# A change to a kernel

A Trainium2 kernel in Tile for eight cores. Each change is traced through the code before it is run; then its result is given, and at the end why.

## The inputs

From the reference program:

~~~python
D_MODEL = 1024
BATCH = 1
SEQ = 2048
DEPTH = 1
CONV_CH = D_MODEL // 2
CONV_K = 31
CONV_GROUPS = 8
POOL_CH = D_MODEL // 2
POOL_WINDOWS = (2, 4, 8, 16)
N_POOL_GROUPS = len(POOL_WINDOWS)
POOL_GROUP_CH = POOL_CH // N_POOL_GROUPS
POOL_GROUP_OUT = D_MODEL // N_POOL_GROUPS
N_BRANCH = 2
COL_A_VAL = CONV_CH
COL_A_GATE = 2 * CONV_CH
COL_POOL = 2 * CONV_CH + POOL_CH
COL_GATE_A = COL_POOL + D_MODEL
IN_COLS = COL_POOL + N_BRANCH * D_MODEL
D_FF = ((8 * D_MODEL // 3 + 127) // 128) * 128
FFN_K = 3
ALPHA = (2.0 * DEPTH) ** 0.25
BETA = (8.0 * DEPTH) ** -0.25
LN_EPS = 1e-5
N_MOD = 6
kernel_name = "hybrid_conformer_pool_deepnorm_adaln_block"
_drawn_inputs = setup_float32
def setup_float32(seed: int = 0) -> dict:
    key = jax.random.key(0)
    ks = jax.random.split(key, 24)
    f32 = jnp.float32
    L = DEPTH
    def nrm(k, shape, scale):
        return jax.random.normal(k, shape, f32) * scale
    def gain(k, shape):
        return 1.0 + 0.05 * jax.random.normal(k, shape, f32)
    return {
        "x": jax.random.normal(ks[0], (BATCH, SEQ, D_MODEL), f32),
        "c": jax.random.normal(ks[1], (BATCH, D_MODEL), f32),
        "w_ada": nrm(ks[2], (L, D_MODEL, N_MOD * D_MODEL), 0.5 * D_MODEL ** -0.5),
        "b_ada": nrm(ks[3], (L, N_MOD * D_MODEL), 0.02),
        "w_in": nrm(ks[4], (L, D_MODEL, IN_COLS), D_MODEL ** -0.5),
        "w_dw_a": nrm(ks[5], (L, CONV_K, CONV_CH), CONV_K ** -0.5),
        "b_dw_a": nrm(ks[6], (L, CONV_CH), 0.02),
        "ln_a_g": gain(ks[7], (L, CONV_CH)),
        "ln_a_b": nrm(ks[8], (L, CONV_CH), 0.02),
        "w_pw_a": nrm(ks[9], (L, CONV_CH, D_MODEL), BETA * CONV_CH ** -0.5),
        "w_pool": nrm(ks[10], (L, N_POOL_GROUPS, POOL_GROUP_CH, POOL_GROUP_OUT), BETA * POOL_GROUP_CH ** -0.5),
        "pool_scale": gain(ks[11], (L, D_MODEL)),
        "w_out": nrm(ks[12], (L, D_MODEL, D_MODEL), BETA * D_MODEL ** -0.5),
        "ln1_g": gain(ks[13], (L, D_MODEL)),
        "ln1_b": nrm(ks[14], (L, D_MODEL), 0.02),
        "w_up": nrm(ks[15], (L, D_MODEL, 2 * D_FF), BETA * D_MODEL ** -0.5),
        "w_dw_f": nrm(ks[16], (L, FFN_K, 2 * D_FF), FFN_K ** -0.5),
        "b_dw_f": nrm(ks[17], (L, 2 * D_FF), 0.02),
        "w_down": nrm(ks[18], (L, D_FF, D_MODEL), BETA * D_FF ** -0.5),
        "ln2_g": gain(ks[19], (L, D_MODEL)),
        "ln2_b": nrm(ks[20], (L, D_MODEL), 0.02),
    }
def setup_float32(seed=0):
    import zlib
    import numpy as np
    out = dict(_drawn_inputs(seed))
    spreads = {}
    factors = {'b_ada': 8.0,
     'b_dw_a': 8.0,
     'ln_a_g': 33.883,
     'ln_a_b': 64.0,
     'pool_scale': 24.919,
     'ln1_b': 2.865,
     'b_dw_f': 28.287,
     'ln2_b': 2.95}
    for name, (base, spread) in spreads.items():
        noise = np.random.default_rng([zlib.crc32(name.encode()), seed]).standard_normal(out[name].shape)
        drawn = base * np.exp(spread * noise) if base else spread * noise
        out[name] = __import__('jax').numpy.asarray(drawn.astype(out[name].dtype))
    for name, factor in factors.items():
        out[name] = (out[name] * factor).astype(out[name].dtype)
    return out
def setup_inputs():
    return {k: jnp.asarray(v).astype(jnp.bfloat16) for k, v in setup_float32(0).items()}
~~~

## The kernel

This version passes the check below. Lines that stand in the diff are not repeated here, as marked.

~~~python
# ... lines 1 to 5 stand in the diff
BF = mybir.dt.bfloat16
F32 = mybir.dt.float32
AF = mybir.ActivationFunctionType
OP = mybir.AluOpType
ALPHA = 2.0 ** 0.25
EPS = 1e-5
NT = 256
HALO = 32
T = NT + HALO
# ... lines 15 to 20 stand in the diff
    bf = ml_dtypes.bfloat16
    ident = np.eye(128, dtype=np.float32)
    i4 = np.zeros((128, 32), np.float32)
    for p in range(128):
        i4[p, p % 32] = 1
    esel = np.zeros((128, 32), np.float32)
    for s in range(4):
        for q in range(8):
            j = 30 - 4 * q - s
            if j >= 0:
                esel[j, s * 8 + q] = 0.5
    shared = np.concatenate([ident, i4, esel], axis=1).astype(bf)
    g = np.zeros((128, 256), np.float32)
    for p in range(128):
        for m in range(128):
# ... lines 36 to 42 stand in the diff
        if r > 0:
            for j in range(2):
                per[r, 2 * (r - 1) + j, 1 + j] = 1.0
        for gi, w in enumerate((2, 4, 8, 16)):
            for t in range(16):
                per[r, :, 3 + gi * 16 + t] = w / min(t + 1, w) if r == 0 else 1.0
    return shared, per, fid
def kernel(tc, ins, outs):
    nc = tc.nc
    out = outs[0]
    shared_np, per_np, fid_np = consts()
    shared_d = nc.inline_tensor(shared_np, name="c_shared")
    per_d = nc.inline_tensor(per_np, name="c_per")
    fid_d = nc.inline_tensor(fid_np, name="c_fid")
    x = ins["x"]
    SYNC = mybir.DependencyInfo(mybir.DependencyClass.Sync, mybir.DependencyReason.DATA)
    def after(later, earlier):
        tc.add_manual_dep(later.ins, earlier.ins.name, SYNC, reason="queue depth")
    with tc.sbuf_pool(name="w", bufs=10) as wp, tc.sbuf_pool(name="k", bufs=1) as kp, \
            tc.sbuf_pool(name="d", bufs=2) as dp, tc.sbuf_pool(name="b", bufs=2) as bp, \
            tc.psum_pool(name="ps", bufs=8) as pp, tc.manual_schedule():
        def bank(shape, dt=F32, name="bank"):
            return pp.tile(shape, dt, tag="bank", name=name)
        c_sb = kp.tile([128, 8], BF, name="c_sb")
        nc.scalar.dma_start(out=c_sb[:], in_=ins["c"][0, :].rearrange("(p j) -> p j", j=8))
        csh = kp.tile([128, 192], BF, name="csh")
        nc.scalar.dma_start(out=csh[:], in_=shared_d[:, :])
        nc.scalar.preload_act_table_set("gelu_apprx_tanh_and_others")
        pid = nc.sync.partition_id()
        xt = kp.tile([128, 3, D], BF, name="xt")
        nc.sync.dma_start(out=xt[:, 0, :], in_=x[0, bass.ds(pid * 256, 128), :])
        wa1 = kp.tile([128, 8, 256], BF, name="wa1")
        nc.sync.dma_start(out=wa1[:], in_=ins["w_ada"][0, :, bass.ds(pid * 256, 256)].rearrange("(p j) n -> p j n", j=8))
        ba = kp.tile([128, 6], BF, name="ba")
        nc.sync.dma_start(out=ba[:, 0:2], in_=ins["b_ada"][0, bass.ds(pid * 256, 256)].rearrange("(p b) -> p b", b=2))
        nc.sync.dma_start(out=xt[:, 1, :], in_=x[0, bass.ds(pid * 256 + 128, 128), :])
        nc.sync.dma_start(out=xt[0:32, 2, :], in_=x[0, bass.ds((pid + 7) % 8 * 256 + 224, 32), :])
        wdw = kp.tile([31, 512], BF, name="wdw")
        nc.sync.dma_start(out=wdw[:], in_=ins["w_dw_a"][0])
        nc.sync.dma_start(out=ba[:, 2:6], in_=ins["b_ada"][0, bass.ds(2048 + pid * 512, 512)].rearrange("(p b) -> p b", b=4))
        ident = csh[:, 0:128]
        i4 = csh[:, 128:160]
        esel = csh[:, 160:192]
        mhalf = kp.tile([128, 4], F32, name="mhalf")
        nc.vector.memset(mhalf[:], -0.5)
        ones_b = kp.tile([128, 1], BF, name="ones_b")
        nc.vector.memset(ones_b[:], 1.0)
        th_c = kp.tile([128, 8], F32, name="th_c")
        nc.scalar.activation(th_c[:], c_sb[:], AF.Tanh, scale=0.5)
        sc_f = kp.tile([128, 8], F32, name="sc_f")
        nc.vector.scalar_tensor_tensor(sc_f[:], th_c[:], 1.0, c_sb[:], OP.add, OP.mult)
        sc = kp.tile([128, 8], BF, name="sc")
        nc.vector.tensor_scalar(sc[:], sc_f[:], 0.5, None, OP.mult)
        def stats(src, n, st, mv):
            for h in range(2):
                nc.vector.bn_stats(st[0:n, h, :], src[h])
            nc.vector.bn_aggr(mv, st[0:n].rearrange("p h f -> p (h f)"))
        st = kp.tile([128, 3, 2, 6], F32, name="st")
        mv = kp.tile([128, 3, 2], F32, name="mv")
        rs = kp.tile([128, 4], F32, name="rs")
        ve = kp.tile([128, 4], F32, name="ve")
        xh = kp.tile([128, 3, D], BF, name="xh", tag="xh")
        def xstats(i):
            n = 128 if i < 2 else 32
            stats([xt[0:n, i, 0:512], xt[0:n, i, 512:1024]], n, st[:, i], mv[0:n, i, :])
            nc.vector.tensor_scalar(ve[0:n, i:i + 1], mv[0:n, i, 1:2], EPS, None, OP.add)
        def xpow(i):
            n = 128 if i < 2 else 32
            nc.gpsimd.tensor_tensor(rs[0:n, i:i + 1], ve[0:n, i:i + 1], mhalf[0:n, 0:1], OP.pow)
        def xnorm(i):
            n = 128 if i < 2 else 32
            nc.vector.tensor_scalar(xh[0:n, i, :], xt[0:n, i, :], mv[0:n, i, 0:1], rs[0:n, i:i + 1], OP.subtract, OP.mult)
        def matvec(wa, nb, boff, name):
            ps = bank([128, nb], name=f"ps_{name}")
            wv_ = wa.rearrange("p j (m b) -> p j b m", b=nb)
            for b in range(nb):
                for j in range(8):
                    nc.tensor.matmul(ps[:, b:b + 1], wv_[:, j, b, :], sc[:, j:j + 1], start=j == 0, stop=j == 7)
            mine = kp.tile([128, nb], F32, name=f"mine_{name}")
            last = nc.vector.tensor_tensor(mine[:], ps[:], ba[:, boff:boff + nb], OP.add)
            return mine, last
        def gather(mine, nb, name):
            every = kp.tile([128, 8, nb], F32, name=f"every_{name}")
            with tc.collective(replica_groups=GROUPS, shared_outs=[every[:]], sems=1) as cc:
# ... lines 127 to 132 stand in the diff
        ev1 = gather(mine1, 2, "m1")
        xnorm(0)
        queue = []
        def stream(out_, in_, gate=None, depth=3):
            d = nc.sync.dma_start(out=out_, in_=in_)
            if gate is not None:
                after(d, gate)
            if len(queue) >= depth:
                after(d, queue[-depth])
            queue.append(d)
        def wpiece(name):
            return wp.tile([128, 4096], BF, tag="w", name=name)
        w_in = ins["w_in"][0].rearrange("(r p b) n -> p r b n", p=128, b=2)
        def kview(t, nk, n):
            return t.rearrange("p (k n) -> p k n", k=nk, n=n)
        wvg = []
        for i in range(2):
            t = wpiece(f"wvg{i}")
            tv = t[:].rearrange("p (h r b n) -> p h r b n", h=2, r=4, b=2)
            for h in range(2):
                for b in range(2):
                    stream(tv[:, h, :, b], w_in[:, :, b, 512 * h + 256 * i:512 * h + 256 * i + 256],
                           gate=mine1_done if not queue else None, depth=5)
            wvg.append(t[:].rearrange("p (h k n) -> p h k n", h=2, k=8))
        wa2 = wpiece("wa2")
        stream(wa2[:].rearrange("p (k n) -> p k n", k=8),
               ins["w_ada"][0, :, bass.ds(2048 + pid * 512, 512)].rearrange("(p j) n -> p j n", j=8), depth=2)
        cper = kp.tile([128, 67], F32, name="cper")
        nc.sync.dma_start(out=cper[:], in_=per_d[bass.ds(pid, 1), :, :].rearrange("o p f -> (o p) f"))
        mask = cper[:, 0:1]
        wcol = {}
        for i, name in enumerate(("wp", "ga0", "ga1", "gb0", "gb1")):
            t = wpiece(name)
            c0 = 1024 + 512 * i
            for b in range(2):
                stream(t[:].rearrange("p (r b n) -> p r b n", r=4, b=2)[:, :, b], w_in[:, :, b, c0:c0 + 512], depth=4)
            wcol[name] = t[:].rearrange("p (k n) -> p k n", k=8)
            if i == 0:
                va = kp.tile([12, 128], BF, name="va")
                for q, n in enumerate(("b_dw_a", "ln_a_g", "ln_a_b")):
                    nc.sync.dma_start(out=va[4 * q:4 * q + 4, :], in_=ins[n][0].rearrange("(k p) -> k p", p=128))
        rows = {}
        def row(n):
            rows[n] = kp.tile([128, D], BF, name=f"row_{n}")
            nc.sync.dma_start(out=rows[n][:], in_=ins[n][0:1, :].partition_broadcast(128))
# ... lines 178 to 229 stand in the diff
                nc.tensor.matmul(psw[32 * s:32 * s + 32, g, :], wdw[:, 32 * g:32 * g + 32], esel[0:31, 8 * s:8 * s + 8],
                                 start=True, stop=True, tile_position=(0, 32 * s), skip_group_check=True)
        wv = kp.tile([128, 16, 8], BF, name="wv")
        nc.scalar.copy(wv[:], psw[:])
        wd_t = bp.tile([128, 4096], BF, tag="big", name="wd")
        wd = wd_t[:].rearrange("p (g q c) -> p g q c", g=16, q=8)
        nc.gpsimd.tensor_tensor(wd.rearrange("p g q c -> p (g q) c"),
                                i4.unsqueeze(1).broadcast_to([128, 128, 32]),
                                wv[:].rearrange("p g q -> p (g q)").unsqueeze(2).broadcast_to([128, 128, 32]), OP.mult)
        hT = kp.tile([128, 8, T], BF, name="hT", tag="hT")
        xv = xh[:].rearrange("p i (r c b) -> p i r b c", r=4, b=2)
        pxs = []
        for k2 in range(4):
# ... lines 243 to 255 stand in the diff
        def proj(w, t0, n, ps):
            for k in range(8):
                nc.tensor.matmul(ps, w[:, k, :], hT[:, k, t0:t0 + n], start=k == 0, stop=k == 7)
        ya = kp.tile([128, 4, T], BF, name="ya")
        for c in range(4):
            w = wvg[c // 2]
            c0 = (c % 2) * 128
            pg = bank([128, T], name="pg")
            proj(w[:, 1, :, c0:c0 + 128], 0, T, pg[:])
            pv = bank([128, T], name="pv")
            proj(w[:, 0, :, c0:c0 + 128], 0, T, pv[:])
            tg = dp.tile([128, T], BF, name="tg")
            nc.scalar.activation(tg[:], pg[:], AF.Tanh, scale=0.5)
            nc.vector.scalar_tensor_tensor(ya[:, c, :], tg[:], 1.0, pv[:], OP.add, OP.mult)
        mine2, _ = matvec(wa2[:].rearrange("p (k n) -> p k n", k=8), 4, 2, "m2")
        ev2 = gather(mine2, 4, "m2")
        nc.vector.tensor_scalar(ya[:, :, 0:HALO], ya[:, :, 0:HALO], mask, None, OP.mult)
        R = kp.tile([128, 4, 4, T], BF, name="R", tag="f")
# ... lines 274 to 282 stand in the diff
            proj(wcol["wp"][:, :, 128 * c:128 * c + 128], 0, T, pu[:])
            nc.scalar.copy(u[:, c, :], pu[:])
        nc.gpsimd.tensor_tensor(u[:, :, 0:HALO], u[:, :, 0:HALO],
                                mask.unsqueeze(2).broadcast_to([128, 4, HALO]), OP.mult)
        cur = u
        for lev in range(4):
            sh = 1 << lev
            lo = (2 << lev) - 1
            nxt = sA if lev % 2 == 0 else sB
            nc.gpsimd.tensor_tensor(nxt[:, lev:4, lo:T], cur[:, lev:4, lo:T], cur[:, lev:4, lo - sh:T - sh], OP.add)
# ... lines 293 to 305 stand in the diff
        vaT = kp.tile([128, 12], F32, name="vaT")
        nc.scalar.copy(vaT[:], psv[:])
        hga = kp.tile([128, 8], F32, name="hga")
        nc.vector.tensor_scalar(hga[:], vaT[:, 4:12], 0.5, None, OP.mult)
        y = kp.tile([128, 2, 4, NT], BF, name="y", tag="y")
        for k in range(4):
            ps = bank([128, NT], name="pconv")
            for q in range(8):
                for g in range(4):
                    nc.tensor.matmul(ps[32 * g:32 * g + 32, :], wd[:, 4 * k + g, q, :],
                                     R[:, k, g, HALO - 4 * q:HALO - 4 * q + NT], start=q == 0, stop=q == 7,
                                     tile_position=(0, 32 * g), skip_group_check=True)
            nc.scalar.activation(y[:, 0, k, :], ps[:], AF.Identity, bias=vaT[:, k:k + 1])
            nc.scalar.activation(y[:, 1, k, :], ps[:], AF.Square, bias=vaT[:, k:k + 1])
        pl = kp.tile([128, 4, NT], BF, name="pl")
        for g in range(4):
# ... lines 322 to 328 stand in the diff
        sc2p = kp.tile([128, 8], F32, name="sc2p")
        nc.vector.tensor_scalar(sc2p[:], ev2[:, 16:24], 1.0, None, OP.add)
# ... lines 331 to 347 stand in the diff
                for k in range(4):
                    nc.tensor.matmul(pst[:, i, j:j + 1], y[:, j, k, 128 * i:128 * i + 128], ones_b[:], start=k == 0, stop=k == 3)
        sst = kp.tile([128, 2, 2], F32, name="sst")
        nc.vector.tensor_scalar(sst[:], pst[:], 1.0 / 512, None, OP.mult)
        m2t = kp.tile([128, 2], F32, name="m2t")
        nc.vector.tensor_tensor(m2t[:], sst[:, :, 0], sst[:, :, 0], OP.mult)
# ... lines 354 to 387 stand in the diff
            ts = slice(128 * i, 128 * i + 128)
            for m in range(0, 8, 2):
                pb = bank([128, 2, 128], name="pb")
                pa = bank([128, 2, 128], name="pa")
                for mm in range(2):
                    nc.tensor.matmul(pb[:, mm, :], wpl[:, m // 2, mm * 128:mm * 128 + 128], pl[:, m // 2, ts], start=True, stop=True)
                for mm in range(2):
                    for k in range(4):
                        nc.tensor.matmul(pa[:, mm, :], wpwv[:, k, 128 * (m + mm):128 * (m + mm) + 128], ya2[:, k, ts], start=k == 0, stop=k == 3)
                mb = dp.tile([128, 2, 128], BF, name="mb")
                nc.vector.scalar_tensor_tensor(mb[:], tab[:, 1, m:m + 2, ts], 1.0, pb[:], OP.add, OP.mult)
                ma = dp.tile([128, 2, 128], BF, name="ma")
                nc.vector.scalar_tensor_tensor(ma[:], tab[:, 0, m:m + 2, ts], 1.0, pa[:], OP.add, OP.mult)
                nc.vector.tensor_tensor(mg[:, m:m + 2, ts], ma[:], mb[:], OP.add)
        x1 = kp.tile([128, 2, D], BF, name="x1")
        xh2 = kp.tile([128, 2, D], BF, name="xh2", tag="xh")
        h2 = kp.tile([128, 8, NT + 2], BF, name="h2")
        x2v = xh2[:].rearrange("p i (r c b) -> p i r b c", r=2, b=4)
        def outproj(i):
            pm = []
            for h in range(2):
                ps = bank([128, 512], name="pm")
                nc.tensor.matmul(ps[:], ident, xt[:, i, 512 * h:512 * h + 512], start=True, stop=False)
                for k in range(8):
                    nc.tensor.matmul(ps[:], mg[:, k, 128 * i:128 * i + 128],
                                     wo[k // 4][:, (k % 4) * 1024 + 512 * h:(k % 4) * 1024 + 512 * h + 512],
                                     start=False, stop=k == 7)
                pm.append(ps)
            return pm
        def midln(i, pm):
            s_ = dp.tile([128, 2, 2, 6], F32, name="ms")
            a_ = dp.tile([128, 2, 4], F32, name="ma_")
            stats([p[:] for p in pm], 128, s_[:, 0], a_[:, 0, 0:2])
            nc.vector.tensor_scalar(a_[:, 0, 2:3], a_[:, 0, 1:2], EPS / ALPHA ** 2, None, OP.add)
            nc.gpsimd.tensor_tensor(a_[:, 0, 3:4], a_[:, 0, 2:3], mhalf[:, 0:1], OP.pow)
            lt = [dp.tile([128, 512], F32, name="lt", tag="lt") for h in range(2)]
            for h in range(2):
                sl = slice(512 * h, 512 * h + 512)
                nc.vector.scalar_tensor_tensor(lt[h][:], pm[h][:], a_[:, 0, 0:1], rows["ln1_g"][:, sl], OP.subtract, OP.mult)
            for h in range(2):
                sl = slice(512 * h, 512 * h + 512)
                nc.vector.scalar_tensor_tensor(x1[:, i, sl], lt[h][:], a_[:, 0, 3:4], rows["ln1_b"][:, sl], OP.mult, OP.add)
                nc.vector.bn_stats(s_[:, 1, h, :], x1[:, i, sl])
            nc.vector.bn_aggr(a_[:, 1, 0:2], s_[:, 1].rearrange("p h f -> p (h f)"))
            nc.vector.tensor_scalar(a_[:, 1, 2:3], a_[:, 1, 1:2], EPS, None, OP.add)
            nc.gpsimd.tensor_tensor(a_[:, 1, 3:4], a_[:, 1, 2:3], mhalf[:, 0:1], OP.pow)
            for h in range(2):
# ... lines 435 to 456 stand in the diff
        pm0 = outproj(0)
        f = kp.tile([128, NFF, NT], BF, name="f", tag="f")
# ... lines 459 to 465 stand in the diff
            nc.tensor.transpose(psf[:, j, :], vf[:, j, :], ident[0:44, 0:44])
# ... lines 467 to 477 stand in the diff
        ph = bank([128, 8, 2], name="ph")
        halv = hal[:].rearrange("q (r c b) -> q r b c", r=2, b=4)
        for k in range(8):
            nc.tensor.matmul(ph[:, k, :], halv[:, k // 4, k % 4, :], selb[:], start=True, stop=True)
# ... lines 482 to 511 stand in the diff
            v = upchunk(j, 0)
            gl = dp.tile([128, NT], BF, name="gl")
            nc.scalar.activation(gl[:], g[:], AF.Gelu_apprx_tanh)
# ... lines 515 to 521 stand in the diff
                nc.tensor.matmul(ps[64 * h:64 * h + 64, :], ident[:, m0:m0 + 64], x1[:, i, 512 * h:512 * h + 512],
                                 start=True, stop=False, tile_position=(0, 64 * h), skip_group_check=True)
            for j in range(NFF):
                for h in range(2):
# ... lines 526 to 540 stand in the diff
            nc.gpsimd.tensor_tensor(a_[:, 7:8], a_[:, 6:7], mhalf[:, 0:1], OP.pow)
            t = dp.tile([128, 512], F32, name="lt", tag="lt")
# ... lines 543 to 558 stand in the diff
~~~

## The check

Each version is built for the chip and then run in the instruction-level simulator with its race detector on. The run must end, and the outputs must be finite and agree with the reference within bounds. A version can fail by a data race, a semaphore race, a deadlock, NaN or inf, wrong values, a read of memory that it has not written, or a refusal by the build. The simulator fills memory that was never written with NaN and refuses most reads of bytes that still belong to an earlier tile. Tile gives a tile its slot at its first write; tiles of one tag take their slots in the order in which the code first writes them, while other ready work may be reordered; a deadlock over slots is found when the kernel is built.

## Change 1, to the kernel above

~~~diff
--- before.py
+++ after.py
@@ -1,5 +1,7 @@
 import numpy as np
 import ml_dtypes
+from concourse.libnrt import ArmIdentity
+from concourse.kernels.custom_comms.operand import get_peer_info
 import concourse.bass as bass
 import concourse.tile as tile
 from concourse import mybir
@@ -15,6 +17,7 @@
 NFF = 22
 D = 1024
 GROUPS = [list(range(8))]
+BY_LOGICAL = {ArmIdentity(k, n=128).logical: ArmIdentity(k, n=128).pa for k in range(128)}
 def input_shard_spec():
     return {}
 def consts():
@@ -36,7 +39,7 @@
             if p % 64 == m % 64:
                 g[p, m] = 0.5
                 g[p, 128 + m] = 0.5 if p < 64 else -0.5
-    fid = np.concatenate([ident, g], axis=1)
+    fid = g
     per = np.zeros((8, 128, 1 + 2 + 64), np.float32)
     for r in range(8):
         per[r, :, 0] = 0.0 if r == 0 else 1.0
@@ -127,6 +130,11 @@
                 inc = cc.remote_dma_broadcast_einops(every[:], mine[:], remote_sem=cc.sems[0], repeat="R p f -> S p R f")
                 cc.wait_inc(cc.sems[0], inc, acquire=[every[:]])
             return every[:].rearrange("p r b -> p (r b)")
+        def warm(n):
+            ps = bank([128, 512], name="warm")
+            for _ in range(n):
+                nc.tensor.matmul(ps[:], ident, xt[:, 0, 0:512], start=True, stop=True)
+        warm(4)
         xstats(0)
         xpow(0)
         mine1, mine1_done = matvec(wa1[:], 2, 0, "m1")
@@ -178,52 +186,64 @@
         wpool = kp.tile([128, 4, 256], BF, name="wpool")
         nc.sync.dma_start(out=wpool[:], in_=ins["w_pool"][0].rearrange("g c d -> c g d"))
         row("pool_scale")
-        wpw = wpiece("wpw")
-        stream(wpw[:].rearrange("p (k n) -> p k n", k=4), ins["w_pw_a"][0].rearrange("(k p) n -> p k n", p=128), depth=2)
         wo = []
-        for i in range(2):
+        def load_wo(i):
             t = wpiece(f"wo{i}")
             stream(t[:].rearrange("p (k n) -> p k n", k=4),
                    ins["w_out"][0, 512 * i:512 * i + 512, :].rearrange("(k p) n -> p k n", p=128), depth=2)
             wo.append(t)
+        load_wo(0)
+        wpw = wpiece("wpw")
+        stream(wpw[:].rearrange("p (k n) -> p k n", k=4), ins["w_pw_a"][0].rearrange("(k p) n -> p k n", p=128), depth=2)
+        load_wo(1)
         row("ln1_g")
         row("ln1_b")
         vf = kp.tile([44, 4, 128], BF, name="vf")
         for j in range(3):
             nc.sync.dma_start(out=vf[:, j, :], in_=ins["w_dw_f"][0, j].rearrange("(k p) -> k p", p=128))
         nc.sync.dma_start(out=vf[:, 3, :], in_=ins["b_dw_f"][0].rearrange("(k p) -> k p", p=128))
-        fid = kp.tile([128, 384], F32, name="fid")
-        nc.sync.dma_start(out=fid[:], in_=fid_d[:, :])
-        ident_f = fid[:, 0:128]
-        wup = []
+        wup, wdn = [], []
         w_up = ins["w_up"][0].rearrange("(r p b) n -> p r b n", p=128, b=4)
-        for i in range(11):
+        def load_up(i):
             t = wpiece(f"wup{i}")
             tv = t[:].rearrange("p (h r b n) -> p h r b n", h=2, r=2, b=4)
             for h in range(2):
                 for r in range(2):
                     stream(tv[:, h, r], w_up[:, r, :, 2816 * h + 256 * i:2816 * h + 256 * i + 256], depth=7)
             wup.append(t[:].rearrange("p (h k n) -> p h k n", h=2, k=8))
-            if i == 1:
-                row2 = {}
-                for n in ("ln2_g", "ln2_b"):
-                    row2[n] = kp.tile([128, 512], BF, name=f"row_{n}")
-                    for h in range(2):
-                        nc.sync.dma_start(out=row2[n][64 * h:64 * h + 64, :],
-                                          in_=ins[n][0:1, 512 * h:512 * h + 512].partition_broadcast(64))
-        wdn = []
-        for i in range(6):
+        def load_down(i):
             t = wpiece(f"wdn{i}")
             nk = 4 if i < 5 else 2
             stream(t[:, 0:nk * 1024].rearrange("p (k n) -> p k n", k=nk),
-                   ins["w_down"][0, 512 * i:512 * i + 128 * nk, :].rearrange("(k p) n -> p k n", p=128), depth=2)
+                   ins["w_down"][0, 512 * i:512 * i + 128 * nk, :].rearrange("(k p) n -> p k n", p=128), depth=3)
             wdn.append(t)
+        load_up(0)
+        load_up(1)
+        load_down(0)
+        fid = kp.tile([128, 256], F32, name="fid")
+        nc.sync.dma_start(out=fid[:], in_=fid_d[:, :])
+        row2 = {}
+        for n in ("ln2_g", "ln2_b"):
+            row2[n] = kp.tile([128, 512], BF, name=f"row_{n}")
+            for h in range(2):
+                nc.sync.dma_start(out=row2[n][64 * h:64 * h + 64, :],
+                                  in_=ins[n][0:1, 512 * h:512 * h + 512].partition_broadcast(64))
+        load_up(2)
+        for i in range(1, 6):
+            load_down(i)
+            load_up(i + 2)
+        for i in range(8, 11):
+            load_up(i)
+        hs = kp.tile([32, 4], F32, name="hs")
+        nc.scalar.activation(xh[0:32, 2, :], xt[0:32, 2, :], AF.Identity, accum_out=hs[:, 0:1])
         xstats(1)
         xpow(1)
-        xstats(2)
+        nc.vector.tensor_scalar(hs[:, 1:2], hs[:, 0:1], -1.0 / D, None, OP.mult)
+        nc.scalar.activation(xh[0:32, 2, :], xt[0:32, 2, :], AF.Square, bias=hs[:, 1:2], accum_out=hs[:, 2:3])
+        xnorm(1)
+        nc.vector.tensor_scalar(ve[0:32, 2:3], hs[:, 2:3], 1.0 / D, EPS, OP.mult, OP.add)
         xpow(2)
-        xnorm(1)
-        xnorm(2)
+        nc.vector.tensor_scalar(xh[0:32, 2, :], xt[0:32, 2, :], hs[:, 1:2], rs[0:32, 2:3], OP.add, OP.mult)
         psw = bank([128, 16, 8], name="psw")
         for s in range(4):
             for g in range(16):
@@ -243,13 +263,15 @@
             ps = bank([128, 2, T], BF, name="ps_xT")
             pxs.append(ps)
         for i, n, o in ((0, 128, 32), (1, 128, 160), (2, 32, 0)):
+            if i == 1:
+                warm(4)
             for k in range(8):
                 nc.tensor.transpose(pxs[k // 2][:, k % 2, o:o + n], xv[0:n, i, k // 2, k % 2, :], ident[0:n, 0:n])
         sc1p = kp.tile([128, 8], F32, name="sc1p")
         nc.vector.tensor_scalar(sc1p[:], ev1[:, 8:16], 1.0, None, OP.add)
         for k in range(8):
             src = pxs[k // 2][:, k % 2, :]
-            if k % 2 == 0:
+            if k in (0, 2, 4, 5, 7):
                 nc.vector.tensor_scalar(hT[:, k, :], src, sc1p[:, k:k + 1], ev1[:, k:k + 1], OP.mult, OP.add)
             else:
                 nc.scalar.activation(hT[:, k, :], src, AF.Identity, bias=ev1[:, k:k + 1], scale=sc1p[:, k:k + 1])
@@ -274,9 +296,9 @@
         for s in range(4):
             for g in range(4):
                 nc.vector.tensor_copy(R[32 * s:32 * s + 32, :, g, s:T], ya[32 * g:32 * g + 32, :, 0:T - s])
-        u_t = kp.tile([128, 4, T], F32, name="u")
-        sA_t = kp.tile([128, 4, T], F32, name="sA")
-        sB_t = kp.tile([128, 4, T], F32, name="sB")
+        u_t = kp.tile([128, 4, T], F32, name="u", tag="t_u")
+        sA_t = kp.tile([128, 4, T], F32, name="sA", tag="t_sA")
+        sB_t = kp.tile([128, 4, T], F32, name="sB", tag="t_sB")
         u, sA, sB = u_t[:], sA_t[:], sB_t[:]
         for c in range(4):
             pu = bank([128, T], name="pu")
@@ -293,13 +315,15 @@
             cur = nxt
         tab_t = bp.tile([128, 4096], BF, tag="big", name="tab")
         tab = tab_t[:].rearrange("p (a m t) -> p a m t", a=2, m=8)
+        def gate_half(ab, i, half):
+            w = wcol[("ga0", "ga1", "gb0", "gb1")[2 * ab + half]]
+            ps = bank([128, 4, 128], name="pgate")
+            for mm in range(4):
+                proj(w[:, :, 128 * mm:128 * mm + 128], HALO + 128 * i, 128, ps[:, mm, :])
+            nc.scalar.activation(tab[:, ab, 4 * half:4 * half + 4, 128 * i:128 * i + 128], ps[:], AF.Tanh, scale=0.5)
         def gates(ab, i):
-            for half in range(2):
-                w = wcol[("ga0", "ga1", "gb0", "gb1")[2 * ab + half]]
-                ps = bank([128, 4, 128], name="pgate")
-                for mm in range(4):
-                    proj(w[:, :, 128 * mm:128 * mm + 128], HALO + 128 * i, 128, ps[:, mm, :])
-                nc.scalar.activation(tab[:, ab, 4 * half:4 * half + 4, 128 * i:128 * i + 128], ps[:], AF.Tanh, scale=0.5)
+            gate_half(ab, i, 0)
+            gate_half(ab, i, 1)
         gates(0, 1)
         psv = bank([128, 12], BF, name="psv")
         nc.tensor.transpose(psv[:], va[:], ident[0:12, 0:12])
@@ -322,7 +346,9 @@
             sw = sA if g % 2 == 0 else sB
             nc.vector.tensor_tensor(sw[:, g, HALO:HALO + 16], sw[:, g, HALO:HALO + 16], cper[:, 3 + 16 * g:19 + 16 * g], OP.mult)
             nc.vector.scalar_tensor_tensor(pl[:, g, :], sw[:, g, HALO:T], 1.0 / (2 << g), u[:, g, HALO:T], OP.mult, OP.subtract)
-        gates(1, 1)
+        wpl = kp.tile([128, 4, 256], BF, name="wpl")
+        nc.vector.scalar_tensor_tensor(wpl[:].rearrange("p g d -> p (g d)"), wpool[:].rearrange("p g d -> p (g d)"), 2.0,
+                                       rows["pool_scale"][:], OP.mult, OP.mult)
         gb = kp.tile([128, 16], BF, name="gb")
         nc.vector.tensor_scalar(gb[:, 0:8], ev2[:, 0:8], 0.25 / ALPHA, None, OP.mult)
         nc.vector.tensor_scalar(gb[:, 8:16], ev2[:, 24:32], 1.0 / ALPHA, None, OP.mult)
@@ -331,17 +357,7 @@
         sh2 = ev2[:, 8:16]
         sh2m = kp.tile([128, 8], F32, name="sh2m")
         nc.vector.tensor_scalar(sh2m[:], sh2, mask, None, OP.mult)
-        grow = kp.tile([128, 2, D], BF, name="grow")
-        for gi in range(2):
-            for r in range(2):
-                ps = bank([128, 128, 4], name="ps_g")
-                for b in range(4):
-                    k = 8 * gi + 4 * r + b
-                    nc.tensor.matmul(ps[:, :, b], gb[:, k:k + 1].broadcast_to([128, 128]), ident, start=True, stop=True)
-                nc.scalar.copy(grow[:, gi, 512 * r:512 * r + 512], ps[:].rearrange("p n b -> p (n b)"))
-        def prescale(eng, t, k0, k1, gi):
-            v = t[:, 1024 * k0:1024 * k1].rearrange("p (k n) -> p k n", n=1024)
-            eng.tensor_tensor(v, v, grow[:, gi:gi + 1, :].broadcast_to([128, k1 - k0, D]), OP.mult)
+        gate_half(1, 1, 0)
         pst = bank([128, 2, 2], name="pst")
         for i in range(2):
             for j in range(2):
@@ -354,34 +370,49 @@
         vt = kp.tile([128, 2], F32, name="vt")
         nc.vector.tensor_tensor(vt[:], sst[:, :, 1], m2t[:], OP.subtract)
         nc.vector.tensor_scalar(vt[:], vt[:], 0.0, EPS, OP.max, OP.add)
-        rr = kp.tile([128, 2, 2], F32, name="rr")
-        nc.gpsimd.tensor_tensor(rr[:, 0, :], vt[:], mhalf[:, 0:2], OP.pow)
-        nc.vector.scalar_tensor_tensor(rr[:, 1, :], sst[:, :, 0], -1.0, rr[:, 0, :], OP.mult, OP.mult)
-        wpl = kp.tile([128, 4, 256], BF, name="wpl")
-        nc.vector.scalar_tensor_tensor(wpl[:].rearrange("p g d -> p (g d)"), wpool[:].rearrange("p g d -> p (g d)"), 2.0,
-                                       rows["pool_scale"][:], OP.mult, OP.mult)
-        prescale(nc.gpsimd, wo[0], 0, 2, 0)
+        rr = kp.tile([128, 2], F32, name="rr")
+        nc.gpsimd.tensor_tensor(rr[:], vt[:], mhalf[:, 0:2], OP.pow)
+        rb = kp.tile([128, 2, 2], BF, name="rb")
+        nc.vector.scalar_tensor_tensor(rb[:, 1, :], sst[:, :, 0], -1.0, rr[:], OP.mult, OP.mult)
+        nc.vector.tensor_copy(rb[:, 0, :], rr[:])
+        grow = kp.tile([128, 2, D], BF, name="grow")
+        for gi in range(2):
+            for r in range(2):
+                ps = bank([128, 128, 4], name="ps_g")
+                for b in range(4):
+                    k = 8 * gi + 4 * r + b
+                    nc.tensor.matmul(ps[:, :, b], gb[:, k:k + 1].broadcast_to([128, 128]), ident, start=True, stop=True)
+                nc.scalar.copy(grow[:, gi, 512 * r:512 * r + 512], ps[:].rearrange("p n b -> p (n b)"))
+        def prescale(eng, t, k0, k1, gi):
+            v = t[:, 1024 * k0:1024 * k1].rearrange("p (k n) -> p k n", n=1024)
+            eng.tensor_tensor(v, v, grow[:, gi:gi + 1, :].broadcast_to([128, k1 - k0, D]), OP.mult)
+        prescale(nc.vector, wo[0], 0, 2, 0)
+        prescale(nc.vector, wo[0], 2, 4, 0)
+        gate_half(1, 1, 1)
+        prs = bank([128, 2, 2, 128], name="prs")
+        RS = kp.tile([128, 2, 2, 128], BF, name="RS")
+        for i in (1, 0):
+            for j in range(2):
+                nc.tensor.matmul(prs[:, i, j, :], rb[:, j, i:i + 1].broadcast_to([128, 128]), ident, start=True, stop=True)
+        nc.vector.tensor_copy(RS[:, 1], prs[:, 1])
+        ya2 = kp.tile([128, 4, NT], BF, name="ya2")
+        def ynorm(i):
+            ts = slice(128 * i, 128 * i + 128)
+            t1 = kp.tile([128, 4, 128], BF, name="t1", tag="t1")
+            nc.vector.tensor_tensor(t1[:], y[:, 0, :, ts], RS[:, i, 0:1, :].broadcast_to([128, 4, 128]), OP.mult)
+            nc.vector.tensor_tensor(t1[:], t1[:], RS[:, i, 1:2, :].broadcast_to([128, 4, 128]), OP.add)
+            t2 = kp.tile([128, 4, 128], BF, name="t2", tag="t2")
+            z = kp.tile([128, 4, 128], BF, name="z", tag="z")
+            for k in range(4):
+                nc.scalar.activation(t2[:, k, :], t1[:, k, :], AF.Tanh, bias=hga[:, 4 + k:5 + k], scale=hga[:, k:k + 1])
+                nc.vector.tensor_scalar(z[:, k, :], t1[:, k, :], vaT[:, 4 + k:5 + k], vaT[:, 8 + k:9 + k], OP.mult, OP.add)
+            nc.vector.scalar_tensor_tensor(ya2[:, :, ts], t2[:], 1.0, z[:], OP.add, OP.mult)
+        gate_half(0, 0, 0)
+        ynorm(1)
+        nc.vector.tensor_copy(RS[:, 0], prs[:, 0])
         prescale(nc.gpsimd, wo[1], 0, 2, 0)
-        gates(0, 0)
-        prs = bank([128, 2, NT], name="prs")
-        for j in range(2):
-            for i in range(2):
-                nc.tensor.matmul(prs[:, j, 128 * i:128 * i + 128], rr[:, j, i:i + 1].broadcast_to([128, 128]), ident_f,
-                                 start=True, stop=True)
-        RS = kp.tile([128, 2, NT], BF, name="RS")
-        nc.vector.tensor_copy(RS[:], prs[:])
-        ya2 = kp.tile([128, 4, NT], BF, name="ya2")
-        for k in range(4):
-            t1 = dp.tile([128, NT], BF, name="t1")
-            nc.vector.tensor_tensor(t1[:], y[:, 0, k, :], RS[:, 0, :], OP.mult)
-            nc.vector.tensor_tensor(t1[:], t1[:], RS[:, 1, :], OP.add)
-            t2 = dp.tile([128, NT], BF, name="t2")
-            nc.scalar.activation(t2[:], t1[:], AF.Tanh, bias=hga[:, 4 + k:5 + k], scale=hga[:, k:k + 1])
-            z = dp.tile([128, NT], BF, name="z")
-            nc.vector.tensor_scalar(z[:], t1[:], vaT[:, 4 + k:5 + k], vaT[:, 8 + k:9 + k], OP.mult, OP.add)
-            nc.vector.scalar_tensor_tensor(ya2[:, k, :], t2[:], 1.0, z[:], OP.add, OP.mult)
-        prescale(nc.vector, wo[0], 2, 4, 0)
-        prescale(nc.vector, wo[1], 2, 4, 0)
+        prescale(nc.gpsimd, wo[1], 2, 4, 0)
+        gate_half(0, 0, 1)
         mg = kp.tile([128, 8, NT], BF, name="mg")
         wpwv = wpw[:].rearrange("p (k n) -> p k n", k=4)
         def merge(i):
@@ -435,22 +466,25 @@
                 sl = slice(512 * h, 512 * h + 512)
                 nc.vector.tensor_scalar(xh2[:, i, sl], x1[:, i, sl], a_[:, 1, 0:1], a_[:, 1, 3:4], OP.subtract, OP.mult)
         def h2T(i):
-            for k2 in range(4):
-                ps = bank([128, 2, 128], BF, name="ps_h2")
-                for kk in range(2):
-                    k = 2 * k2 + kk
-                    nc.tensor.transpose(ps[:, kk, :], x2v[:, i, k // 4, k % 4, :], ident)
-                k = 2 * k2
-                dst = slice(2 + 128 * i, 130 + 128 * i)
-                nc.vector.tensor_scalar(h2[:, k, dst], ps[:, 0, :], sc2p[:, k:k + 1], sh2[:, k:k + 1], OP.mult, OP.add)
-                nc.scalar.activation(h2[:, k + 1, dst], ps[:, 1, :], AF.Identity, bias=sh2[:, k + 1:k + 2], scale=sc2p[:, k + 1:k + 2])
+            ps = bank([128, 8, 128], BF, name="ps_h2")
+            dst = slice(2 + 128 * i, 130 + 128 * i)
+            for k in range(8):
+                nc.tensor.transpose(ps[:, k, :], x2v[:, i, k // 4, k % 4, :], ident)
+            for k in range(8):
+                if k in (0, 2, 4, 5, 7):
+                    nc.vector.tensor_scalar(h2[:, k, dst], ps[:, k, :], sc2p[:, k:k + 1], sh2[:, k:k + 1], OP.mult, OP.add)
+                else:
+                    nc.scalar.activation(h2[:, k, dst], ps[:, k, :], AF.Identity, bias=sh2[:, k:k + 1], scale=sc2p[:, k:k + 1])
         merge(1)
+        ynorm(0)
         pm1 = outproj(1)
         midln(1, pm1)
         hal = kp.tile([16, D], BF, name="hal")
         with tc.collective(replica_groups=GROUPS, shared_outs=[hal[:]], sems=1) as cc:
             inc = cc.remote_dma_broadcast_einops(hal[:], xh2[126:128, 1, :], remote_sem=cc.sems[0], repeat="R p f -> S (R p) f")
             cc.wait_inc(cc.sems[0], inc, acquire=[hal[:]])
+        prescale(nc.gpsimd, wdn[0], 0, 2, 1)
+        prescale(nc.gpsimd, wdn[0], 2, 4, 1)
         gates(1, 0)
         merge(0)
         h2T(1)
@@ -459,7 +493,7 @@
         def up_mm(ps, j, h, c0, c1):
             w = wup[j // 2]
             for k in range(8):
-                nc.tensor.matmul(ps[:, c0:c1], w[:, h, k, (j % 2) * 128:(j % 2) * 128 + 128], h2[:, k, c0:c1],
+                nc.tensor.matmul(ps, w[:, h, k, (j % 2) * 128:(j % 2) * 128 + 128], h2[:, k, c0:c1],
                                  start=k == 0, stop=k == 7)
         psf = bank([128, 4, 44], BF, name="psf")
         for j in range(4):
@@ -467,11 +501,13 @@
         vfT = kp.tile([128, 4, 44], F32, name="vfT")
         nc.scalar.copy(vfT[:], psf[:])
         midln(0, pm0)
-        first = [(0, 1), (0, 0), (1, 1), (1, 0)]
-        held = {}
-        for j, h in first:
-            held[j, h] = bank([128, NT + 2], name="pup")
-            up_mm(held[j, h], j, h, 130, 258)
+        early = [(j, h) for j in range(6) for h in (1, 0)]
+        pre = [kp.tile([128, 4, T], F32, name=f"pre{i}", tag=f"t_{n}") for i, n in enumerate(("u", "sA", "sB"))]
+        upre = {jh: pre[n // 4][:, n % 4, 0:NT + 2] for n, jh in enumerate(early)}
+        for jh in early:
+            ps = bank([128, 128], name="pup1")
+            up_mm(ps[:], *jh, 130, 258)
+            nc.scalar.copy(upre[jh][:, 130:258], ps[:])
         h2T(0)
         selb = kp.tile([16, 2], BF, name="selb")
         nc.vector.tensor_copy(selb[:], cper[0:16, 1:3])
@@ -482,30 +518,38 @@
         hh = kp.tile([128, 8, 2], F32, name="hh")
         nc.vector.tensor_tensor(hh[:], ph[:], sc2p[:].unsqueeze(2).broadcast_to([128, 8, 2]), OP.mult)
         nc.vector.tensor_tensor(h2[:, :, 0:2], hh[:], sh2m[:].unsqueeze(2).broadcast_to([128, 8, 2]), OP.add)
-        for i in range(6):
+        for i in range(1, 6):
             nk = 4 if i < 5 else 2
             for k in range(0, nk, 2):
                 prescale(nc.gpsimd, wdn[i], k, k + 2, 1)
+        def early_rest(jh):
+            ps = bank([128, 130], name="pup0")
+            up_mm(ps[:], *jh, 0, 130)
+            nc.scalar.copy(upre[jh][:, 0:130], ps[:])
         def upchunk(j, h):
-            if (j, h) in held:
-                ps = held[j, h]
-                up_mm(ps, j, h, 0, 130)
+            if (j, h) in upre:
+                u_ = upre[j, h]
             else:
                 ps = bank([128, NT + 2], name="pup")
-                up_mm(ps, j, h, 0, 258)
+                up_mm(ps[:], j, h, 0, 258)
+                u_ = ps[:]
             m = 22 * h + j
             a = dp.tile([128, NT], BF, name="fa")
-            nc.scalar.activation(a[:], ps[:, 2:NT + 2], AF.Identity, bias=vfT[:, 3, m:m + 1], scale=vfT[:, 2, m:m + 1])
+            nc.scalar.activation(a[:], u_[:, 2:NT + 2], AF.Identity, bias=vfT[:, 3, m:m + 1], scale=vfT[:, 2, m:m + 1])
             b = dp.tile([128, NT], BF, name="fb")
-            nc.vector.scalar_tensor_tensor(b[:], ps[:, 1:NT + 1], vfT[:, 1, m:m + 1], a[:], OP.mult, OP.add)
+            nc.vector.scalar_tensor_tensor(b[:], u_[:, 1:NT + 1], vfT[:, 1, m:m + 1], a[:], OP.mult, OP.add)
             c = dp.tile([128, NT], BF, name=f"fc{h}")
-            nc.vector.scalar_tensor_tensor(c[:], ps[:, 0:NT], vfT[:, 0, m:m + 1], b[:], OP.mult, OP.add)
+            nc.vector.scalar_tensor_tensor(c[:], u_[:, 0:NT], vfT[:, 0, m:m + 1], b[:], OP.mult, OP.add)
             return c
+        for jh in early[:4]:
+            early_rest(jh)
         pend = None
         def finish(p):
             j, gl, v = p
             nc.vector.tensor_tensor(f[:, j, :], gl[:], v[:], OP.mult)
         for j in range(NFF):
+            for jh in early[2 * j + 4:2 * j + 6]:
+                early_rest(jh)
             g = upchunk(j, 1)
             if pend is not None:
                 finish(pend)
@@ -515,7 +559,7 @@
             pend = (j, gl, v)
         finish(pend)
         outv = out[0].rearrange("(r q m) (h d) -> q h m r d", r=8, q=4, h=2)
-        def down(q):
+        def down(q, mid=None):
             i, m0 = q // 2, 64 * (q % 2)
             ps = bank([128, 512], name="pd")
             for h in range(2):
@@ -526,15 +570,23 @@
                     o = (j % 4) * 1024 + 512 * h
                     nc.tensor.matmul(ps[64 * h:64 * h + 64, :], f[:, j, 64 * q:64 * q + 64], wdn[j // 4][:, o:o + 512],
                                      start=False, stop=j == NFF - 1, tile_position=(0, 64 * h), skip_group_check=True)
+                if j == 5 and mid is not None:
+                    mid()
             return ps
-        def endln(q, ps):
+        recs = []
+        for q in range(4):
+            rec_t = wpiece(f"rec{q}")
+            recs.append(rec_t[:].rearrange("p (r d) -> p r d", r=8))
+        def endstats(ps):
             s_ = dp.tile([128, 6], F32, name="es")
             nc.vector.bn_stats(s_[:], ps[:])
             a_ = dp.tile([128, 8], F32, name="ea")
             nc.vector.bn_aggr(a_[:, 0:2], s_[:])
+            return a_
+        def endln(q, ps, a_, cc):
             pg = bank([128, 4], name="pgm")
-            nc.tensor.matmul(pg[:, 0:2], fid[:, 128:256], a_[:, 0:2], start=True, stop=True)
-            nc.tensor.matmul(pg[:, 2:3], fid[:, 256:384], a_[:, 0:1], start=True, stop=True)
+            nc.tensor.matmul(pg[:, 0:2], fid[:, 0:128], a_[:, 0:2], start=True, stop=True)
+            nc.tensor.matmul(pg[:, 2:3], fid[:, 128:256], a_[:, 0:1], start=True, stop=True)
             nc.vector.tensor_copy(a_[:, 2:5], pg[:, 0:3])
             nc.vector.scalar_tensor_tensor(a_[:, 5:6], a_[:, 4:5], a_[:, 4:5], a_[:, 3:4], OP.mult, OP.add)
             nc.vector.tensor_scalar(a_[:, 6:7], a_[:, 5:6], EPS / ALPHA ** 2, None, OP.add)
@@ -543,16 +595,29 @@
             nc.vector.scalar_tensor_tensor(t[:], ps[:], a_[:, 2:3], row2["ln2_g"][:], OP.subtract, OP.mult)
             o = dp.tile([128, 512], BF, name="o")
             nc.vector.scalar_tensor_tensor(o[:], t[:], a_[:, 7:8], row2["ln2_b"][:], OP.mult, OP.add)
-            rec_t = wpiece(f"rec{q}")
-            rec = rec_t[:].rearrange("p (r d) -> p r d", r=8)
-            with tc.collective(replica_groups=GROUPS, shared_outs=[rec], sems=1) as cc:
-                inc = cc.remote_dma_broadcast_einops(rec, o[:], remote_sem=cc.sems[0], repeat="R p f -> S p R f")
-                cc.wait_inc(cc.sems[0], inc, acquire=[rec])
-            nc.sync.dma_start(out=outv[q, 0], in_=rec[0:64])
-            nc.scalar.dma_start(out=outv[q, 1], in_=rec[64:128])
-        prev = None
-        for q in range(4):
-            ps = down(q)
-            if prev is not None:
-                pass
-            endln(q, ps)
+            for arm in tc.SwitchCoreId([mybir.EngineType.Pool, mybir.EngineType.SP], n=128):
+                rank = arm.logical % 8
+                if rank:
+                    peer = get_peer_info(arm.pa, BY_LOGICAL[arm.logical - rank])
+                    cc.remote_dma(recs[q][:, rank, :], o[:], remote_sem=cc.sems[q], pid=peer.peer_pid,
+                                  routing_id=peer.peer_routing_id, dma_engine_mask=peer.peer_dma_mask)
+                else:
+                    if q == 0:
+                        cc.wait_entry_barrier(synchronizes=recs)
+                    inc = 0
+                    for r in range(1, 8):
+                        inc += bin(get_peer_info(BY_LOGICAL[arm.logical + r], arm.pa).peer_dma_mask).count("1")
+                    cc.wait_inc(cc.sems[q], inc, acquire=[recs[q]])
+                    for h in range(2):
+                        nc.sync.dma_start(out=outv[q, h][:, 0, :], in_=o[64 * h:64 * h + 64, :])
+                    for h in range(2):
+                        nc.sync.dma_start(out=outv[q, h][:, 1:8, :], in_=recs[q][64 * h:64 * h + 64, 1:8, :])
+        with tc.collective(replica_groups=GROUPS, shared_outs=recs, sems=4) as cc:
+            ps = down(0)
+            for q in range(4):
+                a_ = endstats(ps)
+                if q < 3:
+                    ps_n = down(q + 1, mid=lambda: endln(q, ps, a_, cc))
+                    ps = ps_n
+                else:
+                    endln(q, ps, a_, cc)
~~~

### Trace

1. Hunks in order.
   - Imports and `BY_LOGICAL`.
   - `fid = g` (256 columns).
   - `warm`: one PSUM bank per call.
   - Loads reordered on the sync queue, tag "w", 10 slots; `load_down` depth 3.
   - `hs` statistics for the halo rows.
   - `warm(4)` among the transposes; hT engine split 5/3.
   - Tags `t_u`, `t_sA`, `t_sB`, reused later by `pre`.
   - `gate_half`; `wpl` and `grow` moved; `rb` in bf16; `RS` as [128, i, j, 128]; `ynorm(i)`.
   - Prescales moved between vector and gpsimd.
   - `ps_h2`: eight transposes in one bank.
   - `early`, `upre`, `early_rest`.
   - One closing collective with four `recs`, four semaphores and core-dependent arms.

2. `warm`: does it read before its data arrive? `ident` is `csh[:, 0:128]` and `xt[:, 0, 0:512]` is filled by the second DMA that uses `pid`; both writes precede it in the code, so Tile adds the waits. Output is 512 fp32, 2 KiB, one bank. Each matmul starts and stops, and nothing reads the result. The second call sits beside four `pxs` banks and a released `psw`, within 8.

3. Halo rows. Identity with `accum_out=hs[:, 0:1]` gives the sum; `hs[:, 1:2]` = -sum/1024; Square with that bias accumulates sum((x-mean)^2) into `hs[:, 2:3]`; `ve[0:32, 2:3]` = that/1024 + EPS. `xpow(2)` reads that `ve` and writes `rs[0:32, 2:3]`. The final line is (xt - mean)*rs, overwriting both dummy outputs in `xh[0:32, 2, :]`. All operands start at partition 0. `mv[:, 2]` and `st[:, 2]` lose both writer and printed reader. The accumulator is fp32. The arithmetic matches `xnorm(2)`.

4. Do the "w" slots lock up? Order of first writes: wvg0, wvg1, wa2, wp, ga0, ga1, gb0, gb1, wo0, wpw (10); then wo1, wup0, wup1, wdn0 take the slots of wvg0, wvg1, wa2 and wp, all used early. So wdn0 is resident without any gate finishing, and the gpsimd prescale of wdn0 ahead of `gates(1, 0)` can run.
   - Middle: wup2 and wdn1 take ga0 and ga1 after `gate_half(0, 0, 1)`; wup3 and wdn2 take gb0 and gb1; wup4, wdn3, wup5 take wpw, wo0, wo1 after `merge(0)` and `outproj(0)`.
   - `early` covers j = 0..5, so wup0 to wup2 only; wup2 needs only a gate slot. No cycle.
   - wdn4 takes wup0 after the first four `early_rest`; wup6 takes wup1 after loop j=1, where `early[6:8]` is (3,1),(3,0); wdn5 takes wup2 after j=3; wup7 takes wup3 after j=7; wup8, wup9 and wup10 follow wup4, wup5, wup6 (j = 9, 11, 13). Each arrives before its own j = 14, 16, 18, 20.

5. Can gpsimd waiting on wdn4 and wdn5 stop that chain? The prescales of wdn1..wdn5 follow the `midln(0)` pow on that queue, and the printed up-projection loop uses PE, scalar and vector only. wup0 therefore frees without gpsimd. The hal send might sit behind the blocked loads if it were issued from sync; its engine is not printed, but the closing switch names Pool besides SP, while its plain DMAs use sync. That suggests Pool for remote sends and is not proof.

6. At the end six wdn slots stay live until `down(3)`, and four `recs` need 6+4 = 10. The last wup reads come before `down(0)`, so exactly four slots are available. The fit is exact.

7. `load_up`/`load_down` indices: up 0, 1; down 0; up 2; then down 1..5 with up 3..7; then up 8..10. Lists hold 11 and 6 in index order. `fid` and `row2` come before `load_up(2)`, so they do not wait on gates.

8. `rb`, `prs`, `RS`. `rb[:, 0, :]` = rr, `rb[:, 1, :]` = -mean*rr; both are written before the matmuls. Out[m, n] = rb[n, j, i], bf16 with bf16 `ident`. Is accuracy lost? `RS` was already bf16 after the fp32 product, so rounding moves rather than multiplies. `prs` is 2*2*128*4 = 2048 bytes, one bank, and its four groups run one after another in disjoint columns, so clearing bits cannot hurt a finished group (the Trainium skill, PSUM: `first_mm` clears bits, not data).

9. `ynorm`: `RS[:, i, 0:1, :]` broadcast to [128, 4, 128] matches `y[:, 0, :, ts]`. `ynorm(1)` precedes `merge(1)`; `RS[:, 0]` is copied before `ynorm(0)`, which precedes `merge(0)`. `tab` quarters: (0,1) by `gates(0, 1)`, (1,1) by two `gate_half`, (0,0) by two more, (1,0) by `gates(1, 0)`; all precede their merge. Prescaled `wo` comes before `outproj(1)`, with `grow` written first.

10. `ps_h2`: 8*128*2 = 2048 bytes, one bank. All transposes come first, then vector and scalar read the same bank. Would that collide? Both touch one tile, and Tile orders any two engines on one bank of one tensor; the collision described in the Trainium skill's PSUM page needs simultaneous access. Unit-step, even-length bf16 runs suit the transpose's pair writes.

11. `upre`: n = 0..11 maps to `pre[n // 4][:, n % 4, 0:258]`, 12 places of 288. `pup1` fills 130:258 and `early_rest` fills 0:130, so `upchunk` reads 0:258 fully written. The rests for j run at loop j-2, or before the loop for j = 0, 1. h2 columns 130:258 come from `h2T(1)`; 0:130 from `h2T(0)` and the halo. `pre` shares slots with `u`, `sA`, `sB`, last read for `pl`. `up_mm` now takes full-width `ps` with matching widths 128, 130, 258. Two SBUF inputs on vector start in the same quadrant.

12. Space: `fid` shrinks 512 bytes; `t1`, `t2`, `z` go from 2*512 to 1024 each, equal; `pre` reuses slots. Growth is a few small tiles (`hs`, `rb`), less than the saving.

13. Tail loop. `mid` runs at j == 5 inside `down(q + 1)`, before `ps` is rebound, so the lambda sees old `ps`, `a_` and `q`. The outer collective opens before `down(0)`. `pg` uses another bank than the two open `pd` banks. `fid[:, 0:128]` and `[:, 128:256]` are the old slices shifted by the dropped identity. `ea` and `o` rotate over two buffers.

14. Arms. Rank r sends `o` to `recs[q][:, rank, :]` of logical - rank, with semaphore q. The root waits on that semaphore for the sum of seven mask popcounts, so one wait per semaphore and no reuse. Row 0 of `recs` is never written, but the store reads `1:8` only and takes row 0 from `o`. Shapes: [64, 512] and [64, 7, 512] match `outv[q, h]`.

15. Do senders write before the root's slots are free? Only the root prints `wait_entry_barrier(synchronizes=recs)`. Whether `remote_dma` waits by itself is inside the helper; the Trainium skill does not say. The explicit root call fits a helper that waits on sending, since the root never sends. Only the root now writes `out`; with the inputs not sharded, one core's full result can serve, though which core is compared is not printed.

16. Weighing: no traced line breaks. The riskiest new access is the remote write into `recs`, whose reuse of wup slots is guarded by `shared_outs=recs` and the entry barrier, and whose reading is closed by `cc.wait_inc(cc.sems[q], inc, acquire=[recs[q]])`. Remaining doubts are the sender's implicit barrier (a race) and outputs of the other cores. The forecast is a pass.

Verdict before the run: it passes the check (chance of passing: 72 in 100).

### Result

The version passed the check.

## Why change 1 passed

A near version read memory that it had not written, or went out of bounds:

~~~text
concourse.bass_interp.WorkerFailure: Worker process crashed during simulation: 2 (exit code 1), 3 (exit code 1), 4 (exit code 1)
Worker 2 raised RuntimeError: Attempt to read data for sbuf tensor rec0_2310 (id: 291) accessed memory that's potentially conflicting with
- wup7_287 (line 152, id: 58)
(The other workers' errors are in this exception's `raised`, and on stderr.)
~~~

From that version to this one:

~~~diff
--- before.py
+++ after.py
@@ -596,9 +596,8 @@
             o = dp.tile([128, 512], BF, name="o")
             nc.vector.scalar_tensor_tensor(o[:], t[:], a_[:, 7:8], row2["ln2_b"][:], OP.mult, OP.add)
-            for arm in tc.SwitchCoreId([mybir.EngineType.Pool], n=128):
+            for arm in tc.SwitchCoreId([mybir.EngineType.Pool, mybir.EngineType.SP], n=128):
                 rank = arm.logical % 8
                 if rank:
-                    root = BY_LOGICAL[arm.logical - rank]
-                    peer = get_peer_info(arm.pa, root)
+                    peer = get_peer_info(arm.pa, BY_LOGICAL[arm.logical - rank])
                     cc.remote_dma(recs[q][:, rank, :], o[:], remote_sem=cc.sems[q], pid=peer.peer_pid,
                                   routing_id=peer.peer_routing_id, dma_engine_mask=peer.peer_dma_mask)
@@ -610,7 +609,8 @@
                         inc += bin(get_peer_info(BY_LOGICAL[arm.logical + r], arm.pa).peer_dma_mask).count("1")
                     cc.wait_inc(cc.sems[q], inc, acquire=[recs[q]])
-            for h, eng in ((0, nc.sync), (1, nc.scalar)):
-                eng.dma_start(out=outv[q, h][:, 1:8, :], in_=recs[q][64 * h:64 * h + 64, 1:8, :])
-                eng.dma_start(out=outv[q, h][:, 0, :], in_=o[64 * h:64 * h + 64, :])
+                    for h in range(2):
+                        nc.sync.dma_start(out=outv[q, h][:, 0, :], in_=o[64 * h:64 * h + 64, :])
+                    for h in range(2):
+                        nc.sync.dma_start(out=outv[q, h][:, 1:8, :], in_=recs[q][64 * h:64 * h + 64, 1:8, :])
         with tc.collective(replica_groups=GROUPS, shared_outs=recs, sems=4) as cc:
             ps = down(0)
~~~

The easiest place to break was the read of `recs[q]` by cores that receive nothing. Only `else`, where `rank` is 0, announces arrivals: every sender targets `BY_LOGICAL[arm.logical - rank]`, rows 1 to 7. Here the store `in_=recs[q][64 * h:64 * h + 64, 1:8, :]` also stands in that `else`, after `cc.wait_inc(..., acquire=[recs[q]])`. That call executes nothing by itself, but the root's later read of the buffer waits for the count. Adding SP to `SwitchCoreId` accompanies the move, since the stores are issued by `nc.sync`.

In the near version only Pool branched and the stores stood after the switch, so every core read `recs[q]`. After a join the dependent waits for the largest count, which the join pads on the other arms, so the wait ends there with no data. The message fits: `rec0` was read while its bytes still belonged to `wup7`, the slot `rec0` takes over. That workers 2, 3 and 4 were non-root is likely; their ranks are not printed.

The deciding rule, from the message and the code: the simulator refuses most reads of a buffer on a core where nothing wrote it, and a store's read of its source, as of `recs[q]` here, is among them.

On a chip. No chip run of this version is shown, and a pass in the simulator leaves that open.

The trace in hindsight. Steps 6, 14 and 15 carried the forecast: six `wdn` tiles plus four `recs` fill 10 slots, and "Only the root now writes `out`". None of them asked directly what a non-root core would read, so the risk was closed only in passing. The message's `wup7` beside `rec0` agrees with the slot count.

Step 2 is false in "the second DMA that uses `pid`": the load of `xt[:, 0, :]` is the first; `wa1` is the second. Step 14's "The root waits on that semaphore" is loose rather than false: `wait_inc` itself holds nothing, and it is the root's later accesses of `recs[q]` that wait for the count.

Step 5 guessed the unprinted engine of the `hal` send; step 15 left the senders' barrier and the compared core open. The simulator run met none of these as a fault.

To carry over. When a gather to all cores becomes a gather to one root inside core-dependent arms, check that each read of the receive buffer stands in the arm whose core receives data; a wait padded at the join supplies no bytes.
